# A change to a kernel

A Trainium2 kernel in raw Bass. Each change is traced through the code before it is run; then its result is given, and at the end why.

## The inputs

From the reference program:

~~~python
D_MODEL = 1024
BATCH = 1
SEQ = 512
DEPTH = 1
DEC_BATCH = 8
DEC_SEQ = 8
PAST_LEN = 4096
PAGE_SIZE = 128
D_MIX = D_MODEL
GLA_WIDTH = D_MIX // 2
GLA_HEADS = 4
GLA_DK = GLA_WIDTH // 2 // GLA_HEADS
GLA_DV = GLA_WIDTH // GLA_HEADS
GLA_RANK = 16
GLA_TAU = 16.0
GLA_CHUNK = 64
GMLP_WIDTH = D_MIX - GLA_WIDTH
GMLP_HEADS = 4
GMLP_DH = GMLP_WIDTH // GMLP_HEADS
GMLP_CHUNK = 128
QK_WIDTH = GLA_HEADS * GLA_DK
N_IN = 2 * QK_WIDTH + 2 * GLA_WIDTH + GLA_RANK + 2 * GMLP_WIDTH
N_EXPERTS = 64
TOP_K = 8
N_GROUPS = 8
TOPK_GROUPS = 4
D_EXPERT = 256
D_SHARED = 256
ROUTE_SCALE = 2.5
ALPHA = (2.0 * DEPTH) ** 0.25
BETA = (8.0 * DEPTH) ** -0.25
kernel_name = 'hymba_gla_gmlp_moe_deepnorm_step'
_drawn_inputs = setup_inputs
def setup_inputs(seed: int = 0) -> dict:
    key = jax.random.key(seed)
    ks = jax.random.split(key, 32)
    f32 = jnp.float32
    nrm = lambda k, shape, scale: jax.random.normal(k, shape, f32) * scale
    L = DEPTH
    col_scale = jnp.concatenate([
        jnp.ones((2 * QK_WIDTH,), f32), jnp.full((GLA_WIDTH,), BETA, f32),
        jnp.ones((GLA_WIDTH + GLA_RANK,), f32), jnp.full((GMLP_WIDTH,), BETA, f32),
        jnp.ones((GMLP_WIDTH,), f32)])
    return {
        'x_prompt': nrm(ks[0], (BATCH, SEQ, D_MODEL), 1.0),
        'x_sample': nrm(ks[1], (DEC_BATCH, DEC_SEQ, D_MODEL), 1.0),
        'state_gla': nrm(ks[2], (L, DEC_BATCH, GLA_HEADS, GLA_DK, GLA_DV), 0.5),
        'w_in': nrm(ks[3], (L, D_MODEL, N_IN), D_MODEL ** -0.5) * col_scale,
        'w_a_up': nrm(ks[4], (L, GLA_RANK, QK_WIDTH), GLA_RANK ** -0.5),
        'b_a': nrm(ks[5], (L, QK_WIDTH), 0.1),
        'gla_norm_g': 1.0 + nrm(ks[6], (L, GLA_HEADS, GLA_DV), 0.1),
        'gmlp_ln_g': 1.0 + nrm(ks[7], (L, GMLP_WIDTH), 0.1),
        'gmlp_ln_b': nrm(ks[8], (L, GMLP_WIDTH), 0.1),
        'w_s': nrm(ks[9], (L, GMLP_HEADS, GMLP_CHUNK, GMLP_CHUNK), GMLP_CHUNK ** -0.5),
        'b_s': 1.0 + nrm(ks[10], (L, GMLP_HEADS, GMLP_CHUNK), 0.1),
        'gmlp_norm_g': 1.0 + nrm(ks[11], (L, GMLP_HEADS, GMLP_DH), 0.1),
        'w_out': nrm(ks[12], (L, D_MIX, D_MODEL), D_MIX ** -0.5 * BETA),
        'ln1_g': 1.0 + nrm(ks[13], (L, D_MODEL), 0.1),
        'ln1_b': nrm(ks[14], (L, D_MODEL), 0.1),
        'w_router': nrm(ks[15], (L, D_MODEL, N_EXPERTS), D_MODEL ** -0.5),
        'router_bias': nrm(ks[16], (L, N_EXPERTS), 0.01),
        'w_gate': nrm(ks[17], (L, N_EXPERTS, D_MODEL, D_EXPERT), D_MODEL ** -0.5),
        'w_up': nrm(ks[18], (L, N_EXPERTS, D_MODEL, D_EXPERT), D_MODEL ** -0.5),
        'w_down': nrm(ks[19], (L, N_EXPERTS, D_EXPERT, D_MODEL), D_EXPERT ** -0.5 * BETA),
        'ws_gate': nrm(ks[20], (L, D_MODEL, D_SHARED), D_MODEL ** -0.5),
        'ws_up': nrm(ks[21], (L, D_MODEL, D_SHARED), D_MODEL ** -0.5),
        'ws_down': nrm(ks[22], (L, D_SHARED, D_MODEL), D_SHARED ** -0.5 * BETA),
        'ln2_g': 1.0 + nrm(ks[23], (L, D_MODEL), 0.1),
        'ln2_b': nrm(ks[24], (L, D_MODEL), 0.1),
    }
def setup_inputs(seed=0):
    import zlib
    import numpy as np
    out = dict(_drawn_inputs(seed))
    spreads = {}
    factors = {}
    for name, (base, spread) in spreads.items():
        noise = np.random.default_rng([zlib.crc32(name.encode()), seed]).standard_normal(out[name].shape)
        drawn = base * np.exp(spread * noise) if base else spread * noise
        out[name] = __import__('jax').numpy.asarray(drawn.astype(out[name].dtype))
    for name, factor in factors.items():
        out[name] = (out[name] * factor).astype(out[name].dtype)
    return out
~~~

## The kernel

This version passes the check below. Parts that the changes do not touch are left out, as marked.

~~~python
from contextlib import ExitStack
import concourse.bass as bass
from concourse import mybir
F32 = mybir.dt.float32
BF16 = mybir.dt.bfloat16
U32 = mybir.dt.uint32
ALU = mybir.AluOpType
ACT = mybir.ActivationFunctionType
AX = mybir.AxisListType
P = 128
BANK = 512
D = 1024
KT = D // P
# ... lines 14 to 18 left out
    def take(self, name, banks=1):
        got = []
        for _ in range(banks):
            b = self.next
            self.next = (b + 1) % self.banks
            self.count[b] += 1
            got.append((b, self.count[b]))
        self.of[name] = got
def hybrid_layer(nc, x_prompt, x_sample, state_gla, w_in, w_a_up, b_a, gla_norm_g, gmlp_ln_g, gmlp_ln_b,
                 w_s, b_s, gmlp_norm_g, w_out, ln1_g, ln1_b, w_router, router_bias, w_gate, w_up, w_down,
                 ws_gate, ws_up, ws_down, ln2_g, ln2_b,
                 y_prompt, y_sample, state_prompt, state_sample, v_sample):
    SEQ = x_prompt.shape[1]
    DB, DS = x_sample.shape[0], x_sample.shape[1]
    H, DK, DV = state_gla.shape[2:]
    RANK = w_a_up.shape[1]
    PAIRS = H // 2
    NE, FE = w_gate.shape[1], w_gate.shape[3]
    NG = 8
    GE = NE // NG
    TOPG = 4
    TOPK = 8
    CH = 64
    N = SEQ + DB * DS
    NT = SEQ // P + 1
# ... lines 44 to 49 stand in the diff
    AHEAD = 4
    MC = 5
    FK = FE // P
    OQ, OK_, OV, OG = 0, H * DK, 2 * H * DK, 2 * H * DK + H * DV
    OA = OG + H * DV
    OU = OA + RANK
    OVB = OU + 512
    assert NT == 5 and NE % 4 == 0 and ROWS[-1] == 64 and N <= 640 and FE == 256 and D == 1024
    with ExitStack() as ctx:
        def sb(name, shape, dt=F32):
            return ctx.enter_context(nc.sbuf_tensor(name, shape, dt))
        def sem(name):
            return ctx.enter_context(nc.semaphore(name))
        psum = ctx.enter_context(nc.psum_tensor("psum", [P, 8, BANK], F32))
        wring = sb("wring", [P, 2 * 6144])
        xT = sb("xT", [P, KT, N])
        x_sb = sb("x_sb", [P, NT, D])
        merged = sb("merged", [P, KT, N])
        arena = sb("arena", [P, 14848])
# ... lines 69 to 71 left out
        ident = sb("ident", [P, P])
        mean_w = sb("mean_w", [P, P])
        ones_w = sb("ones_w", [P, P])
        before = sb("before", [P, P])
        cum_p = sb("cum_p", [P, 3, P])
        cum_s = sb("cum_s", [NS, 3, NS])
        mid_p = sb("mid_p", [P, P])
        mid_s = sb("mid_s", [NS, NS])
        upto = sb("upto", [P, P])
        tri8 = sb("tri8", [P, NG, NG])
        slot10k = sb("slot10k", [P, P])
        part = sb("part", [P, 1])
        seq_mask = sb("seq_mask", [NS, DB])
        wsT = sb("wsT", [P, H, P])
        wsT_s = sb("wsT_s", [NS, H, NS])
        bs = sb("bs", [P, H, P])
        wr = sb("wr", [P, KT, NE])
        rbias = sb("rbias", [P, NE])
        wa = sb("wa", [P, H * DK])
        alrT = sb("alrT", [P, N])
        walr = sb("walr", [P, KT, 32])
        gn_gla = sb("gn_gla", [P, H])
        gn_gmlp = sb("gn_gmlp", [P, H])
# ... lines 95 to 112 left out
        h_dram = nc.dram_tensor("h_rows", (N, D), F32, kind="Internal").ap()
        sum_dram = nc.dram_tensor("sum_rows", (N + P, D), F32, kind="Internal").ap()
        chunk = [wring[:, c * 4096:(c + 1) * 4096].rearrange("p (k n) -> p k n", k=KT) for c in range(3)]
        S0 = wring[:, 4096:4096 + 2048].rearrange("p (r b v) -> p r b v", r=PAIRS, b=DB)
        k2m = wring[0:NS, 6144:8192].rearrange("p (b n) -> p b n", b=DB)
        E = arena[:, 0:5120].rearrange("p (t r k n) -> p t r k n", t=NT, r=PAIRS, k=4)
        v_a = arena[:, 5120:7680].rearrange("p (t n) -> p t n", t=NT)
        v_b = arena[:, 7680:10240].rearrange("p (t n) -> p t n", t=NT)
        qkT = arena[:, 10240:12544].rearrange("p (f n) -> p f n", f=4)
        S = arena[:, 10240:12544].rearrange("p (c r v) -> p c r v", c=NCH + 1, r=PAIRS)
        la = arena[:, 12544:13824].rearrange("p (t n) -> p t n", t=NT)
        k2 = la
        scT = arena[:, 13824:14848].rearrange("p (u h n) -> p u h n", u=2, h=H)[:, :, :, :]
        hg = arena[:, 0:2048].rearrange("p (u n) -> p u n", u=2)
        hgT = arena[:, 2048:4096].rearrange("p (u n) -> p u n", u=2)
        y_sb = arena[:, 4096:6144].rearrange("p (u n) -> p u n", u=2)
        onehot = arena[:, 6144:6784].bitcast(BF16).rearrange("p (u t n) -> p u t n", u=2, t=NT)
        sg = arena[:, 6784:7296].rearrange("p (u n) -> p u n", u=2)
        hid = arena[:, 7296:7808].rearrange("p (u n) -> p u n", u=2)
        hidT = arena[:, 7808:8320].rearrange("p (u n) -> p u n", u=2)
        ws_gu = arena[:, 8320:12416].rearrange("p (g k n) -> p g k n", g=2, k=KT)
        ws_d = arena[:, 12416:14464].rearrange("p (k n) -> p k n", k=FK)
        sh_silu = merged[:, :, :].rearrange("p k n -> p (k n)")[:, 9 * NT * NE:9 * NT * NE + FK * N].rearrange("p (f n) -> p f n", f=FK)
        sh_hid = work[:, :, :].rearrange("p a n -> p (a n)")[:, 0:FK * N].rearrange("p (f n) -> p f n", f=FK)
        def sh_rows(t):
            if t < NT - 1:
                return xT[:, :, :].rearrange("p k n -> p (k n)")[:, t * D:(t + 1) * D]
            return gln_gb[:, :, :].rearrange("p a n -> p (a n)")
        mflat = merged[:, :, :].rearrange("p k n -> p (k n)")
        def scratch(n, count):
            return mflat[:, n * NT * NE:n * NT * NE + count]
        def gu_w(u):
            return wring[:, u * 6144:u * 6144 + 4096].rearrange("p (g k n) -> p g k n", g=2, k=KT)
        def wd_flat(s):
            if s < 2:
                return wring[:, s * 6144 + 4096:(s + 1) * 6144]
            return arena[:, 8320 + (s - 2) * 2048:8320 + (s - 1) * 2048]
# ... lines 150 to 153 left out
        def tok(t):
            return slice(t * P, t * P + ROWS[t])
# ... lines 156 to 169 left out
        sq_gla, sq_gmlp, gla_ready, gmlp_ready = sem("sq_gla"), sem("sq_gmlp"), sem("gla_ready"), sem("gmlp_ready")
# ... lines 171 to 197 left out
        turns = Turns(8)
        for t in range(NT):
            turns.take(("xT", t, 0))
            turns.take(("xT", t, 1))
        turns.take("alr", 2)
        for f in range(4):
            turns.take(("qk", f), 2)
# ... lines 205 to 224 left out
        for t in range(NT - 1):
            if t < 3:
                turns.take(("u", t + 1), 2)
            if t:
                turns.take(("ms", t - 1))
            turns.take(("o", t), 2)
            turns.take(("sc", t + 1), 2)
            if t == 3:
                turns.take(("mg", 0))
# ... lines 234 to 244 stand in the diff
                turns.take(("mg", t + 2))
            if t < 2:
                turns.take(("sgu", t + 3))
            if t:
                turns.take(("hT", t - 1, 0))
                turns.take(("hT", t - 1, 1))
# ... lines 251 to 253 left out
        turns.take(("sh", 0), 2)
# ... lines 255 to 257 left out
        turns.take(("sh", 1), 2)
        turns.take(("sh", 2), 2)
        turns.take("pos")
        turns.take("cnt")
        turns.take(("sh", 3), 2)
        LAST = list(turns.count)
        def bank(name, n=0):
            return psum[:, turns.of[name][n][0], :]
# ... lines 266 to 269 left out
        def filled(ins, name, n=0):
            ins.then_inc(bank_full[turns.of[name][n][0]], 1)
        def await_full(eng, name, n=0):
            b, turn = turns.of[name][n]
            eng.wait_ge(bank_full[b], turn)
        def emptied(ins, name, n=0):
            ins.then_inc(bank_empty[turns.of[name][n][0]], 1)
# ... lines 277 to 295 left out
        def _(sp):
# ... lines 297 to 299 left out
            w_rows = w_in[0].rearrange("(p k) n -> p k n", k=KT)
            sp.wait_ge(gate_cleared, 1)
            sp.dma_start(walr[:, :, 0:RANK], w_rows[:, :, OA:OA + RANK]).then_inc(walr_loaded, 16)
            sp.dma_start(chunk[0], w_rows[:, :, OQ:OQ + 512]).then_inc(chunk_loaded[0], 16)
# ... lines 304 to 311 left out
            sp.dma_start(chunk[1], w_rows[:, :, OV:OV + 512]).then_inc(chunk_loaded[1], 16)
# ... lines 313 to 329 left out
            await_full(sp, ("qk", 3), 0)
            await_full(sp, ("qk", 3), 1)
            sp.dma_start(chunk[0], w_rows[:, :, OG:OG + 512]).then_inc(chunk_loaded[0], 16)
# ... lines 333 to 345 left out
            sp.dma_start(v_sample[0].rearrange("b s n -> (b s) n"), v_b[0:NS, NT - 1, :]).then_inc(out_stored, 16)
            await_emptied(sp, ("U", NCH - 1))
            sp.dma_start(state_prompt[0, 0].rearrange("(r h) k v -> (h k) r v", h=2), S[:, NCH, :, :]).then_inc(out_stored, 16)
            await_emptied(sp, "Us", 2 * PAIRS - 1)
# ... lines 350 to 353 left out
            for g, w in enumerate((ws_gate, ws_up)):
                sp.dma_start(ws_gu[:, g, :, :], w[0].rearrange("(p k) n -> p k n", k=KT)).then_inc(ws_loaded, 16)
            sp.dma_start(ws_d, ws_down[0].rearrange("(k p) n -> p k n", p=P)).then_inc(ws_loaded, 16)
            for half in range(2):
                spare = slice(N + half * NS, N + (half + 1) * NS)
                sp.dma_start(sum_dram[spare, :], x_sb[NS:P, NT - 1, :]).then_inc(spare_stored, 16)
# ... lines 360 to 379 left out
            await_full(sp, ("sh", 3), 0)
            await_full(sp, ("sh", 3), 1)
# ... lines 382 to 408 left out
        def _(pool):
# ... lines 410 to 469 left out
            pool.tensor_tensor(k2m, k2[0:NS, NT - 1, :].unsqueeze(1).to_broadcast([NS, DB, H * DK]),
                               seq_mask[:, :].unsqueeze(2).to_broadcast([NS, DB, H * DK]), ALU.mult).then_inc(k2m_ready, 1)
# ... lines 472 to 478 left out
            for f in range(FK):
                for g in (f, FK + f):
                    await_emptied(pool, ("sh", g), 0)
                    await_emptied(pool, ("sh", g), 1)
                pool.tensor_tensor(sh_hid[:, f, :], sh_hid[:, f, :], sh_silu[:, f, :], ALU.mult).then_inc(sh_hid_ready, 1)
# ... lines 484 to 492 left out
            def add_rows(u, n):
# ... lines 494 to 498 left out
                pool.indirect_dma_start(sum_dram, bass.IndirectOffsetOnAxis(ap=yrow[:, u:u + 1], axis=0),
                                        y_sb[:, u, :], None, bounds_check=last_row,
                                        oob_is_err=True, compute_op=ALU.add).then_inc(added, 16)
            def add_shared(t):
                r = ROWS[t]
                pool.wait_ge(sh_taken, t + 1)
                pool.tensor_tensor(x_sb[0:r, t, :], x_sb[0:r, t, :], sh_rows(t)[0:r, :], ALU.add).then_inc(sum_ready, 1)
# ... lines 506 to 531 left out
            def further(e, n):
# ... lines 533 to 538 left out
                pool.indirect_dma_start(sum_dram, bass.IndirectOffsetOnAxis(ap=idx[:, 0:1], axis=0), y_sb[:, 0, :], None,
                                        bounds_check=last_row, oob_is_err=True, compute_op=ALU.add).then_inc(x_stored, 16)
            further_slots(pool, further, lambda: None)
            pool.sem_inc(all_added, 1)
            for t in range(NT - 2):
                r = ROWS[t]
                pool.wait_ge(gained2, t + 1)
                pool.tensor_tensor(x_sb[0:r, t, :], x_sb[0:r, t, :], ln_gb[0:r, 1, :], ALU.add).then_inc(out_ready, 1)
        @block.tensor
        def _(pe):
            pe.wait_ge(first_consts, 1)
            def transposes(name, src, t):
                r = ROWS[t]
                for h in range(2):
                    claim(pe, (name, t, h))
                    for k in range(4):
                        ins = pe.transpose(bank((name, t, h))[:, k * P:k * P + r], src[0:r, t, 4 * h + k::KT], ident[0:r, 0:r])
                    filled(ins, (name, t, h))
            for t in range(NT):
                pe.wait_ge(x_loaded[t], 16)
                transposes("xT", x_sb, t)
# ... lines 560 to 572 stand in the diff
                    ins = pe.matmul(bank((name, t)), xT[:, k, tok(t)], chunk[c][:, k, :], start=(k == 0), stop=(k == KT - 1))
                filled(ins, (name, t))
            def sample_rows(outs, rows, ws):
                for k in range(KT):
                    for half, (name, n) in enumerate(outs):
                        ins = pe.matmul(bank(name, n)[half * NS:(half + 1) * NS, :], rows[:, k, SEQ:N], ws[half][:, k, :],
                                        start=(k == 0), stop=(k == KT - 1))
                        if k == KT - 1:
                            filled(ins, name, n)
# ... lines 582 to 590 stand in the diff
            pe.wait_ge(chunk_loaded[0], 16)
            for f in range(4):
                feature_rows(("qk", f), lambda k, f=f: chunk[0][:, k, f * P:(f + 1) * P])
            await_emptied(pe, "alr", 0)
            await_emptied(pe, "alr", 1)
            pe.wait_ge(small_loaded, 16 * SMALL)
            for t in range(NT):
                claim(pe, ("pre", t))
                filled(pe.matmul(bank(("pre", t))[0:ROWS[t], 0:H * DK], alrT[:, tok(t)], wa[:, :], start=True, stop=True), ("pre", t))
# ... lines 600 to 607 left out
            sample_rows(((("va", NT - 1), 0), (("vb", NT - 1), 0)), xT, (chunk[1], chunk[2]))
            pe.wait_ge(la_ready, 2)
            pe.wait_ge(consts_ready, 1)
            for t in range(NT):
# ... lines 612 to 614 left out
                for p in range(PAIRS):
                    filled(pe.matmul(bank(("cum", t), p)[:, 0:3 * r], la[0:r, t, p * P:(p + 1) * P],
                                     cum[:, :, :].rearrange("p k n -> p (k n)"), start=True, stop=True), ("cum", t), p)
            pe.wait_ge(chunk_loaded[0], 32)
            for f in range(4):
                feature_rows(("g", f), lambda k, f=f: chunk[0][:, k, f * P:(f + 1) * P])
            def u_rows(f):
                feature_rows(("u", f), lambda k: chunk[1][:, k, f * P:(f + 1) * P])
            claim(pe, "ws")
            for h in range(H):
                ins = pe.transpose(bank("ws")[:, h * P:(h + 1) * P], work[:, 0, h * P:(h + 1) * P], ident[:, :])
            filled(ins, "ws")
            claim(pe, "ws_s")
            for h in range(H):
                ins = pe.transpose(bank("ws_s")[0:NS, h * NS:(h + 1) * NS], work[0:NS, 1, h * NS:(h + 1) * NS], ident[0:NS, 0:NS])
            filled(ins, "ws_s")
            for t in range(NT):
                pe.wait_ge(qk_ready, PAIRS * (t + 1))
                claim(pe, ("k2", t))
                for p in range(PAIRS):
                    ins = pe.transpose(bank(("k2", t))[0:ROWS[t], p * P:(p + 1) * P], E[:, t, p, 3, 0:ROWS[t]], ident[:, :])
                filled(ins, ("k2", t))
# ... lines 637 to 640 left out
            for c in range(NCH):
# ... lines 642 to 644 left out
                for h in range(H):
                    ins = pe.matmul(bank(("U", c))[DK * (h % 2):DK * (h % 2) + DK, (h // 2) * DV:(h // 2 + 1) * DV],
                                    k2[lo:lo + CH, t, h * DK:(h + 1) * DK], v_a[lo:lo + CH, t, h * DV:(h + 1) * DV],
                                    start=True, stop=True)
                filled(ins, ("U", c))
            def scores(t):
                r = ROWS[t]
                claim(pe, ("sc", t))
                for h in range(H):
                    q = slice(DK * (h % 2), DK * (h % 2) + DK)
                    ins = pe.matmul(bank(("sc", t), h % 2)[0:r, h // 2 * P:h // 2 * P + r], E[q, t, h // 2, 2, 0:r],
                                    E[q, t, h // 2, 0, 0:r], start=True, stop=True)
                    if h > 1:
                        filled(ins, ("sc", t), h % 2)
            def gla_rows(t):
                r = ROWS[t]
                if t < NT - 1:
                    await_emptied(pe, ("U", 2 * t))
                else:
                    pe.wait_ge(S0_loaded, 16 * PAIRS)
                await_emptied(pe, ("sc", t), 0)
                await_emptied(pe, ("sc", t), 1)
                claim(pe, ("o", t))
                def out(h):
                    return bank(("o", t), h % 2)[:, h // 2 * P:h // 2 * P + r]
                if t < NT - 1:
                    parts = [(slice(c * CH, (c + 1) * CH), 2 * t + c) for c in range(2) if 2 * t + c > 0]
                else:
                    parts = [(slice(b * DS, (b + 1) * DS), b) for b in range(DB)]
                for pair in range(PAIRS):
                    heads = (2 * pair, 2 * pair + 1)
                    for h in heads:
                        pe.matmul(out(h), v_a[:, t, h * DV:(h + 1) * DV], scT[:, t % 2, h, 0:r], start=True, stop=True,
                                  skip_group_check=True)
                    for cols, n in parts:
                        for h in heads:
                            q = slice(DK * (h % 2), DK * (h % 2) + DK)
                            state = S[q, n, pair, :] if t < NT - 1 else S0[q, pair, n, :]
                            ins = pe.matmul(out(h)[:, cols], state, E[q, t, pair, 1, cols], start=False, stop=True,
                                            skip_group_check=True)
                            if pair == PAIRS - 1 and n == parts[-1][1]:
                                filled(ins, ("o", t), h % 2)
            def mean_square(name, t, squared, n):
                pe.wait_ge(squared, n * (t + 1))
                claim(pe, (name, t))
                filled(pe.matmul(bank((name, t))[:, 0:H * ROWS[t]], mean_w[:, :], work[:, 0 if name == "ms" else 1, 0:H * ROWS[t]],
                                 start=True, stop=True), (name, t))
            def gated_rows(t):
                r = ROWS[t]
                w = wsT if t < NT - 1 else wsT_s
                pe.wait_ge(vg_ready, t + 1)
                await_emptied(pe, "ws")
                await_emptied(pe, "ws_s")
                claim(pe, ("sgu", t))
                for h in range(H):
                    ins = pe.matmul(bank(("sgu", t))[:, h * r:(h + 1) * r], v_b[0:r, t, h * P:(h + 1) * P], w[:, h, :],
                                    start=True, stop=True)
                filled(ins, ("sgu", t))
            scores(0)
            for t in range(NT - 1):
                if t < 3:
                    u_rows(t + 1)
                if t:
                    mean_square("ms", t - 1, sq_gla, 2)
                gla_rows(t)
                scores(t + 1)
                if t == 3:
                    mean_square("mg", 0, sq_gmlp, 1)
# ... lines 713 to 722 stand in the diff
                for b in range(DB):
                    for hh in range(2):
                        h = 2 * p + hh
                        ins = pe.matmul(bank("Us", 2 * p + b // 4)[DK * hh:DK * hh + DK, (b % 4) * DV:(b % 4 + 1) * DV],
                                        k2m[:, b, h * DK:(h + 1) * DK], v_a[0:NS, NT - 1, h * DV:(h + 1) * DV],
# ... lines 728 to 733 stand in the diff
                claim(pe, ("m", t))
                if t == NT - 1:
                    sample_rows(((("m", t), 0), (("m", t), 1)), merged, (chunk[2], chunk[0]))
                    return
                for n in range(2):
                    w = chunk[2] if n == 0 else chunk[0]
                    for k in range(KT):
                        ins = pe.matmul(bank(("m", t), n), merged[:, k, tok(t)], w[:, k, :],
                                        start=(k == 0), stop=(k == KT - 1))
                    filled(ins, ("m", t), n)
# ... lines 744 to 746 left out
            def router(t):
# ... lines 748 to 750 left out
                for k in range(KT):
                    ins = pe.matmul(bank(("logits", t))[0:ROWS[t], 0:NE], xT[:, k, tok(t)], wr[:, k, :],
                                    start=(k == 0), stop=(k == KT - 1))
                filled(ins, ("logits", t))
            def shared_features(f):
                feature_rows(("sh", f), lambda k: ws_gu[:, f // FK, k, f % FK * P:(f % FK + 1) * P])
            pe.wait_ge(chunk_loaded[2], 32)
            pe.wait_ge(chunk_loaded[0], 48)
            for t in range(NT):
                out_rows(t)
                if t < 3:
                    mean_square("mg", t + 2, sq_gmlp, 1)
                if t < 2:
                    gated_rows(t + 3)
                if t:
                    turn_h(t - 1)
                if t > 1:
                    router(t - 2)
            router(NT - 2)
# ... lines 770 to 781 stand in the diff
            mask = scratch(1, NT * NE).rearrange("p (t e) -> p t e", t=NT)
            pe.wait_ge(mask_ready, 1)
            claim(pe, "pos")
            for t in range(NT):
                ins = pe.matmul(bank("pos")[:, t * NE:(t + 1) * NE], before[:, :], mask[:, t, :], start=True, stop=(t == 0))
                for s in range(t):
                    ins = pe.matmul(bank("pos")[:, t * NE:(t + 1) * NE], ones_w[:, :], mask[:, s, :], start=False, stop=(s == t - 1))
            filled(ins, "pos")
# ... lines 790 to 792 left out
            filled(ins, "cnt")
# ... lines 794 to 796 left out
            def gate_up(u, loads):
                pe.wait_ge(gu_loaded[u], loads)
                for k in range(KT):
                    ins = pe.matmul(psum[:, u, :], hgT[:, u, k * P:(k + 1) * P], gu_w(u)[:, :, k, :], start=(k == 0), stop=(k == KT - 1))
                ins.then_inc(gu_full, 1)
            def hid_transpose(u, rows):
                for k in range(FK):
                    ins = pe.transpose(psum[:, 6, k * P:k * P + rows], hid[0:rows, u, k::FK], ident[0:rows, 0:rows])
# ... lines 805 to 816 left out
            def turn_rows(u):
                for h in range(2):
                    for k in range(4):
                        ins = pe.transpose(psum[:, 2 + h, k * P:(k + 1) * P], hg[:, u, 4 * h + k::KT], ident[:, :])
# ... lines 821 to 888 left out
            def further(e, n):
# ... lines 890 to 895 left out
                for k in range(KT):
                    ins = pe.transpose(psum[:, 2 + k // 4, k % 4 * P:(k % 4 + 1) * P], hg[:, 0, k::KT], ident[:, :])
# ... lines 898 to 900 left out
                for k in range(KT):
                    ins = pe.matmul(psum[:, 0, :], hgT[:, 0, k * P:(k + 1) * P], gu_w(1)[:, :, k, :], start=(k == 0), stop=(k == KT - 1))
                ins.then_inc(x_gu, 1)
                pe.wait_ge(x_hid, n)
                for k in range(FK):
                    ins = pe.transpose(psum[:, 6, k * P:(k + 1) * P], hid[:, 0, k::FK], ident[:, :])
# ... lines 907 to 918 left out
        def _(act):
            count = [0]
            def link(ins):
                count[0] += 1
                ins.then_inc(act_step, 1)
                act.wait_ge(act_step, count[0])
            def heads(view, r):
                return view.rearrange("p (h n) -> p h n", h=4)[:, :, 0:r]
            for t in range(NT):
# ... lines 928 to 937 stand in the diff
            for n, (r, cols) in enumerate(((P, slice(0, (NT - 1) * 256)), (NS, slice((NT - 1) * 256, NT * 256)))):
                tmp = arena[0:r, cols]
                act.wait_ge(negabs_ready, n + 1)
                link(act.activation(tmp, tmp, ACT.Exp))
                act.activation(tmp, tmp, ACT.Ln, bias=ones_w[0:r, 0:1]).then_inc(softplus_ready, 1)
            for t in range(NT):
                await_full(act, ("vb", t))
                emptied(act.activation(v_b[0:ROWS[t], t, :], bank(("vb", t))[P - ROWS[t]:P, :], ACT.Gelu_apprx_tanh), ("vb", t))
            for t in range(NT):
                r = ROWS[t]
                for p in range(PAIRS):
# ... lines 949 to 952 left out
                    emptied(act.activation(E[:, t, p, 3, 0:r], c[:, 2, :], ACT.Exp, scale=1.0 / 16), ("cum", t), p)
            act.wait_ge(vb_var, 1)
            act.activation(rstd[:, :], mv[:, :, 1], ACT.Sqrt, bias=eps5[:, 0:1]).then_inc(vb_std, 1)
            for f in range(4):
                features(("g", f), merged[:, f, :], ACT.Silu)
            for t in range(NT):
                await_full(act, ("k2", t))
                emptied(act.activation(k2[0:ROWS[t], t, :], bank(("k2", t))[0:ROWS[t], 0:256], ACT.Copy), ("k2", t))
            def u_gelu(f):
                features(("u", f), merged[:, 4 + f, :], ACT.Gelu_apprx_tanh)
            def root(name, t, used):
# ... lines 964 to 967 left out
                emptied(act.activation(work[:, 2 if name == "ms" else 3, 0:w], bank((name, t))[:, 0:w], ACT.Sqrt, bias=eps6[:, 0:1]), (name, t))
            def gla_squares(t):
                r = ROWS[t]
                for odd in range(2):
                    await_full(act, ("o", t), odd)
                    act.activation(work[:, 0, 0:4 * r].rearrange("p (h n) -> p h n", h=4)[:, odd::2, :],
                                   heads(bank(("o", t), odd), r)[:, 0:2, :], ACT.Square).then_inc(sq_gla, 1)
            def gmlp_squares(t):
                act.wait_ge(u_gated, t + 1)
                act.activation(work[:, 1, 0:4 * ROWS[t]].rearrange("p (h n) -> p h n", h=4), merged[:, 4:8, tok(t)],
                               ACT.Square).then_inc(sq_gmlp, 1)
# ... lines 979 to 982 left out
            s = scratch(0, NT * NE)
            def turned_half(t):
                await_full(act, ("hT", t, 0))
                emptied(act.activation(xT[:, 0:4, tok(t)], heads(bank(("hT", t, 0)), ROWS[t]), ACT.Copy), ("hT", t, 0))
            def router(t):
                await_full(act, ("logits", t))
                emptied(act.activation(s[0:ROWS[t], t * NE:(t + 1) * NE], bank(("logits", t))[0:ROWS[t], 0:NE], ACT.Sigmoid), ("logits", t))
            u_gelu(0)
            for t in range(NT - 1):
                if t < 3:
                    u_gelu(t + 1)
                if t:
                    root("ms", t - 1, gla_ready)
                gla_squares(t)
                if t == 3:
                    root("mg", 0, gmlp_ready)
                if t >= 2:
                    gmlp_squares(t - 2)
            root("ms", 3, gla_ready)
            gla_squares(4)
            root("mg", 1, gmlp_ready)
            gmlp_squares(2)
            root("ms", 4, gla_ready)
            for t in range(NT):
                if t < 3:
                    root("mg", t + 2, gmlp_ready)
                if t < 2:
                    gmlp_squares(t + 3)
                if t:
                    turned_half(t - 1)
                norm_root(t)
                if t > 1:
# ... lines 1015 to 1025 stand in the diff
            def silu(u, n, rows=P):
                act.wait_ge(gu_full, n)
                act.activation(sg[0:rows, u, :], psum[0:rows, u, 0:FE], ACT.Silu).then_inc(silu_ready, 1)
            def rows_half(u, n):
                act.wait_ge(T_full, n)
                act.activation(hgT[:, u, 0:512], psum[:, 2, :], ACT.Copy).then_inc(TA_ready, 1)
            def shared_rows(t):
# ... lines 1033 to 1062 left out
            def further(e, n):
# ... lines 1064 to 1066 left out
                act.activation(sg[:, 0, :], psum[:, 0, 0:FE], ACT.Silu).then_inc(x_silu, 1)
# ... lines 1068 to 1083 left out
        def _(dve):
# ... lines 1085 to 1090 left out
                return view.rearrange("p (h n) -> p h n", h=4)[:, :, 0:r]
            dve.memset(wa[:, :], 0.0)
            dve.memset(walr[:, :, :], 0.0).then_inc(gate_cleared, 1)
            dve.memset(x_sb[NS:P, NT - 1, :], 0.0)
            link(dve.memset(v_a[NS:P, NT - 1, :], 0.0))
            dve.wait_ge(first_consts, 1)
# ... lines 1097 to 1111 stand in the diff
            await_emptied(dve, ("pre", NT - 1))
            await_emptied(dve, ("pre", NT - 2))
            parts = ((P, slice(0, (NT - 1) * 256)), (NS, slice((NT - 1) * 256, NT * 256)))
            laf = arena[:, 12544:13824]
            for r, cols in parts:
                dve.scalar_tensor_tensor(out=arena[0:r, cols], in0=laf[0:r, cols], scalar=-1.0, in1=laf[0:r, cols],
                                         op0=ALU.mult, op1=ALU.min).then_inc(negabs_ready, 1)
            for n, (r, cols) in enumerate(parts):
                dve.wait_ge(softplus_ready, n + 1)
                dve.scalar_tensor_tensor(out=laf[0:r, cols], in0=laf[0:r, cols], scalar=0.0, in1=arena[0:r, cols],
                                         op0=ALU.min, op1=ALU.subtract).then_inc(la_ready, 1)
            def va_rows(t):
                await_full(dve, ("va", t))
                emptied(dve.tensor_copy(v_a[0:ROWS[t], t, :], bank(("va", t))[0:ROWS[t], :]), ("va", t))
# ... lines 1126 to 1137 left out
            for t in range(NT):
# ... lines 1139 to 1143 left out
                else:
                    link(dve.tensor_copy(ebl_s[:, :, :], E[:, t, :, 1, DS - 1:NS:DS]))
                for p in range(PAIRS):
                    for kind, f in ((0, p), (2, 2 + p)):
                        e = E[:, t, p, kind:kind + 2, 0:r]
                        if (kind, f) == (2, 2 + p):
                            await_emptied(dve, ("qk", f), 0)
                            await_emptied(dve, ("qk", f), 1)
                        ins = dve.scalar_tensor_tensor(out=e, in0=e, scalar=1e30, in1=qkT[:, f, tok(t)].unsqueeze(1).to_broadcast([P, 2, r]),
                                                       op0=ALU.min, op1=ALU.mult)
# ... lines 1154 to 1156 left out
            for t in range(NT):
                r = ROWS[t]
                v = v_b[0:r, t, :]
                link(dve.tensor_scalar(v, v, mv[0:r, t, 0:1], rstd[0:r, t:t + 1], ALU.subtract, ALU.mult))
                link(dve.tensor_tensor(v, v, gln_gb[0:r, 0, :], ALU.mult))
                dve.tensor_tensor(v, v, gln_gb[0:r, 1, :], ALU.add).then_inc(vg_ready, 1)
            for f in range(4):
                await_emptied(dve, ("g", f), 0)
                await_emptied(dve, ("g", f), 1)
                link(dve.tensor_scalar(merged[:, f, :], merged[:, f, :], gn_gla[:, f:f + 1], None, ALU.mult))
            await_full(dve, "ws")
            emptied(dve.tensor_tensor(wsT[:, :, :], bank("ws").rearrange("p (h n) -> p h n", h=H),
                                      upto[:, :].unsqueeze(1).to_broadcast([P, H, P]), ALU.mult), "ws")
            await_full(dve, "ws_s")
            emptied(dve.tensor_tensor(wsT_s[:, :, :], bank("ws_s")[0:NS, 0:H * NS].rearrange("p (h n) -> p h n", h=H),
# ... lines 1172 to 1197 left out
            def gla_gated(t):
                for odd in range(2):
                    m = merged[:, odd:4:2, tok(t)]
                    dve.wait_ge(sq_gla, 2 * t + odd + 1)
                    emptied(dve.tensor_tensor(m, m, heads(bank(("o", t), odd), ROWS[t])[:, 0:2, :], ALU.mult), ("o", t), odd)
            def gla_normed(t):
# ... lines 1204 to 1207 left out
                dve.tensor_tensor(m, m, w, ALU.mult).then_inc(gla_ready, 1)
            def gmlp_gated(t):
# ... lines 1210 to 1225 left out
                dve.tensor_tensor(m, m, gates.rearrange("p (h n) -> p h n", h=H), ALU.mult).then_inc(u_gated, 1)
            def gmlp_normed(t):
                w = rms("mg", t)
                dve.wait_ge(u_gated, t + 1)
                for h in range(H):
                    ins = dve.scalar_tensor_tensor(out=merged[:, 4 + h, tok(t)], in0=merged[:, 4 + h, tok(t)], scalar=gn_gmlp[:, h:h + 1],
                                                   in1=w[:, h, :], op0=ALU.mult, op1=ALU.mult)
# ... lines 1233 to 1240 left out
            def norm(t, std, ready):
# ... lines 1242 to 1245 left out
                link(dve.tensor_scalar(x, x, mv1[0:r, t, 0:1], rstd1[0:r, t:t + 1], ALU.subtract, ALU.mult))
                link(dve.tensor_tensor(x, x, ln_gb[0:r, 0, :], ALU.mult))
                dve.tensor_tensor(x, x, ln_gb[0:r, 1, :], ALU.add).then_inc(ready, 1)
            def turned_half(t):
                await_full(dve, ("hT", t, 1))
                emptied(dve.tensor_copy(xT[:, 4:8, tok(t)], heads(bank(("hT", t, 1)), ROWS[t])), ("hT", t, 1))
# ... lines 1252 to 1266 left out
            for p in range(PAIRS):
                link(dve.tensor_tensor(S0[:, p, :, :], S0[:, p, :, :], ebl_s[:, p, :].unsqueeze(2).to_broadcast([P, DB, DV]), ALU.mult))
                for half in range(2):
                    await_full(dve, "Us", 2 * p + half)
                    ins = dve.tensor_tensor(S0[:, p, 4 * half:4 * half + 4, :], S0[:, p, 4 * half:4 * half + 4, :],
                                            bank("Us", 2 * p + half).rearrange("p (b v) -> p b v", b=4), ALU.add)
                    emptied(ins, "Us", 2 * p + half)
                    await_emptied(dve, "Us", 2 * p + half)
            for t in range(NT):
                r = ROWS[t]
                for n in range(2):
                    await_full(dve, ("m", t), n)
                    x = x_sb[0:r, t, n * 512:(n + 1) * 512]
                    rows = slice(0, P) if t < NT - 1 else slice(n * NS, (n + 1) * NS)
                    emptied(dve.scalar_tensor_tensor(out=x, in0=x, scalar=ALPHA, in1=bank(("m", t), n)[rows, :],
                                                     op0=ALU.mult, op1=ALU.add), ("m", t), n)
                if t < 3:
                    gmlp_normed(t + 2)
                if t < 2:
                    gmlp_gated(t + 3)
                if t:
                    turned_half(t - 1)
                await_emptied(dve, ("m", t), 0)
                await_emptied(dve, ("m", t), 1)
                norm_stats(t, var1_ready)
                norm(t, std1_ready, h_ready)
            turned_half(NT - 1)
            def grp(n):
                return scratch(n, NT * NG)
            def all3(view):
                return view.rearrange("p (t e) -> p t e", t=NT)
            s, mask, sbias = scratch(0, NT * NE), scratch(1, NT * NE), scratch(3, NT * NE)
            t1, t2 = scratch(4, NT * NE), scratch(5, NT * NE)
            m1, m2, cnt2, gs = (scratch(6, 4 * NT * NG)[:, n * NT * NG:(n + 1) * NT * NG] for n in range(4))
            m8 = scratch(7, 8)
            rows1 = scratch(8, NT * NE)
            sums = scratch(7, 8 + NT)[:, 8:8 + NT]
            last = slice((NT - 1) * NE, NT * NE)
            def by8(view):
                return view.rearrange("p (g e) -> p g e", e=GE)
            def over8(view):
                return view.unsqueeze(2).to_broadcast([P, NT * NG, GE])
            await_emptied(dve, ("logits", 0))
            link(dve.memset(s[NS:P, last], 0.0))
            for t in range(NT):
                await_emptied(dve, ("logits", t))
            link(dve.tensor_tensor(all3(sbias), all3(s), rbias[:, :].unsqueeze(1).to_broadcast([P, NT, NE]), ALU.add))
            link(dve.tensor_reduce(m1, by8(sbias), AX.X, ALU.max))
            link(dve.tensor_tensor(by8(t1), by8(sbias), over8(m1), ALU.is_equal))
            link(dve.tensor_reduce(cnt2, by8(t1), AX.X, ALU.add))
            link(dve.scalar_tensor_tensor(out=t1, in0=t1, scalar=NEG, in1=sbias, op0=ALU.mult, op1=ALU.add))
            link(dve.tensor_reduce(m2, by8(t1), AX.X, ALU.max))
            link(dve.tensor_scalar(cnt2, cnt2, 1.5, NEG, ALU.is_lt, ALU.mult))
            link(dve.tensor_tensor(cnt2, cnt2, m1, ALU.add))
            link(dve.tensor_tensor(m2, m2, cnt2, ALU.max))
            link(dve.tensor_tensor(gs, m1, m2, ALU.add))
            g4 = [NT, NG, NG]
            this = gs.rearrange("p (t g) -> p t g", t=NT).unsqueeze(3).to_broadcast([P] + g4)
            other = gs.rearrange("p (t g) -> p t g", t=NT).unsqueeze(2).to_broadcast([P] + g4)
            v1, v2 = (v.rearrange("p (t g o) -> p t g o", t=NT, g=NG) for v in (t1, t2))
            link(dve.tensor_tensor(v1, other, this, ALU.is_equal))
            link(dve.tensor_tensor(v1, v1, tri8[:, :, :].unsqueeze(1).to_broadcast([P] + g4), ALU.mult))
            link(dve.tensor_tensor(v2, other, this, ALU.is_gt))
            link(dve.tensor_tensor(t1, t1, t2, ALU.add))
            link(dve.tensor_reduce(m1, by8(t1), AX.X, ALU.add))
            link(dve.tensor_scalar(m1, m1, TOPG - 0.5, NEG, ALU.is_ge, ALU.mult))
            link(dve.tensor_tensor(by8(sbias), by8(sbias), over8(m1), ALU.add))
            for t in range(NT):
                c = slice(t * NE, (t + 1) * NE)
# ... lines 1336 to 1338 left out
            dve.memset(mask[NS:P, last], 0.0).then_inc(mask_ready, 1)
            dve.wait_ge(mask_ready, 1)
            link(dve.tensor_tensor(t2, s, mask, ALU.mult))
            link(dve.tensor_reduce(sums, all3(t2), AX.X, ALU.add))
            link(dve.memset(sums[NS:P, NT - 1:NT], 1.0))
            link(dve.reciprocal(sums, sums))
            link(dve.tensor_tensor(all3(t2), all3(t2), sums.unsqueeze(2).to_broadcast([P, NT, NE]), ALU.mult))
            link(dve.tensor_scalar(t2, t2, ROUTE_SCALE, None, ALU.mult))
# ... lines 1347 to 1353 left out
            emptied(dve.scalar_tensor_tensor(out=posm[:, :, 0:NE], in0=all3(mask), scalar=HIT, in1=all3(bank("pos")[:, 0:NT * NE]),
                                             op0=ALU.mult, op1=ALU.add), "pos")
            await_full(dve, "cnt")
            emptied(dve.tensor_reduce(m8[0:1, 0:1], bank("cnt")[0:1, 0:NE], AX.X, ALU.max), "cnt")
# ... lines 1358 to 1387 left out
            def hidden(u, n, e):
                dve.wait_ge(silu_ready, n)
                dve.scalar_tensor_tensor(out=hid[:, u, :], in0=sg[:, u, :], scalar=wt_all[:, bass.ds(e, 1)],
                                         in1=psum[:, u, FE:2 * FE], op0=ALU.mult, op1=ALU.mult).then_inc(hid_ready, 1)
# ... lines 1392 to 1438 left out
            class Further:
                def move(self, b):
                    dve.tensor_scalar(posm[:, :, 0:NE], posm[:, :, 0:NE], -float(P), None, ALU.add).then_inc(x_moved, 1)
                    dve.wait_ge(x_moved, b + 1)
                    dve.sem_inc(x_passed, 1)
                def __call__(self, e, n):
# ... lines 1445 to 1453 left out
                    dve.scalar_tensor_tensor(out=hid[:, 0, :], in0=sg[:, 0, :], scalar=wt_all[:, 0:1], in1=psum[:, 0, FE:2 * FE],
                                             op0=ALU.mult, op1=ALU.mult).then_inc(x_hid, 1)
# ... lines 1456 to 1458 left out
            def gain2(t):
# ... lines 1460 to 1462 left out
                dve.tensor_tensor(x, x, ln_gb[0:r, 0, :], ALU.mult).then_inc(gained2, 1)
                if t >= NT - 2:
                    dve.wait_ge(gained2, t + 1)
                    dve.tensor_tensor(x, x, ln_gb[0:r, 1, :], ALU.add).then_inc(last_ready, 1)
            def scale2(t):
# ... lines 1468 to 1470 left out
                dve.scalar_tensor_tensor(out=mv1[0:r, t, 0:1], in0=mv1[0:r, t, 0:1], scalar=-1.0, in1=rstd1[0:r, t:t + 1],
                                         op0=ALU.mult, op1=ALU.mult).then_inc(scale2_ready, 1)
# ... lines 1473 to 1502 left out
~~~

## The check

Each version is built for the chip and then run in the instruction-level simulator with its race detector on. The run must end, and the outputs must be finite and agree with the reference within bounds. A version can fail by a data race, a semaphore race, a deadlock, NaN or inf, wrong values, a read of memory that it has not written, or a refusal by the build. The simulator fills memory that was never written with NaN and refuses most reads of bytes that still belong to an earlier tile.

## Change 1, to the kernel above

~~~diff
--- before.py
+++ after.py
@@ -44,6 +44,8 @@
     ROWS = [P] * (NT - 1) + [DB * DS]
     NS = DB * DS
     NCH = SEQ // CH
+    HALVES = (slice(0, N // 2), slice(N // 2, N))
+    NH = N // 2
     ALPHA = 2.0 ** 0.25
     ROUTE_SCALE = 2.5
     EP = NE + 4
@@ -234,11 +236,11 @@
             if t >= 2:
                 turns.take(("sgu", t - 2))
         turns.take(("ms", 3))
+        turns.take("Us", 4)
         turns.take(("o", 4), 2)
         turns.take(("mg", 1))
         turns.take(("sgu", 2))
         turns.take(("ms", 4))
-        turns.take("Us", 4)
         for t in range(NT):
             turns.take(("m", t), 2)
             if t < 3:
@@ -560,13 +562,13 @@
             for t in range(NT):
                 await_emptied(pe, ("xT", t, 0))
                 await_emptied(pe, ("xT", t, 1))
-            def feature_rows(name, w, m=P):
+            def feature_rows(name, w):
                 claim(pe, name)
                 for k in range(KT):
-                    a = pe.matmul(bank(name, 0)[0:m, 0:SEQ], w(k), xT[:, k, 0:SEQ], start=(k == 0), stop=(k == KT - 1))
-                    b = pe.matmul(bank(name, 1)[0:m, 0:NS], w(k), xT[:, k, SEQ:N], start=(k == 0), stop=(k == KT - 1))
-                filled(a, name, 0)
-                filled(b, name, 1)
+                    for n in range(2):
+                        ins = pe.matmul(bank(name, n)[:, 0:NH], w(k), xT[:, k, HALVES[n]], start=(k == 0), stop=(k == KT - 1))
+                        if k == KT - 1:
+                            filled(ins, name, n)
             def token_rows(name, t, c):
                 claim(pe, (name, t))
                 for k in range(KT):
@@ -582,9 +584,9 @@
             pe.wait_ge(walr_loaded, 16)
             claim(pe, "alr")
             for k in range(KT // 4):
-                for n, cols in ((0, slice(0, SEQ)), (1, slice(SEQ, N))):
+                for n in range(2):
                     for g in range(4):
-                        ins = pe.matmul(bank("alr", n)[32 * g:32 * g + 32, 0:cols.stop - cols.start], walr[:, 2 * g + k, :], xT[:, 2 * g + k, cols],
+                        ins = pe.matmul(bank("alr", n)[32 * g:32 * g + 32, 0:NH], walr[:, 2 * g + k, :], xT[:, 2 * g + k, HALVES[n]],
                                         start=(k == 0), stop=(k == KT // 4 - 1))
                     if k == KT // 4 - 1:
                         filled(ins, "alr", n)
@@ -713,10 +715,6 @@
                 if t >= 2:
                     gated_rows(t - 2)
             mean_square("ms", 3, sq_gla, 2)
-            gla_rows(4)
-            mean_square("mg", 1, sq_gmlp, 1)
-            gated_rows(2)
-            mean_square("ms", 4, sq_gla, 2)
             pe.wait_ge(k2m_ready, 1)
             claim(pe, "Us")
             for p in range(PAIRS):
@@ -728,6 +726,10 @@
                                         start=True, stop=True)
                     if b % 4 == 3:
                         filled(ins, "Us", 2 * p + b // 4)
+            gla_rows(4)
+            mean_square("mg", 1, sq_gmlp, 1)
+            gated_rows(2)
+            mean_square("ms", 4, sq_gla, 2)
             def out_rows(t):
                 pe.wait_ge(gla_ready, t + 1)
                 pe.wait_ge(gmlp_ready, t + 1)
@@ -770,12 +772,12 @@
             pe.wait_ge(ws_loaded, 48)
             claim(pe, ("sh", 0))
             for k in range(KT):
-                ins = pe.matmul(bank(("sh", 0), 0), ws_gu[:, 0, k, 0:P], xT[:, k, 0:SEQ], start=(k == 0), stop=(k == KT - 1))
+                ins = pe.matmul(bank(("sh", 0), 0)[:, 0:NH], ws_gu[:, 0, k, 0:P], xT[:, k, HALVES[0]], start=(k == 0), stop=(k == KT - 1))
             filled(ins, ("sh", 0), 0)
             turn_h(NT - 1)
             router(NT - 1)
             for k in range(KT):
-                ins = pe.matmul(bank(("sh", 0), 1)[:, 0:NS], ws_gu[:, 0, k, 0:P], xT[:, k, SEQ:N], start=(k == 0), stop=(k == KT - 1))
+                ins = pe.matmul(bank(("sh", 0), 1)[:, 0:NH], ws_gu[:, 0, k, 0:P], xT[:, k, HALVES[1]], start=(k == 0), stop=(k == KT - 1))
             filled(ins, ("sh", 0), 1)
             shared_features(1)
             shared_features(2)
@@ -928,10 +930,9 @@
                 await_full(act, ("xT", t, 0))
                 emptied(act.activation(xT[:, 0:4, tok(t)], heads(bank(("xT", t, 0)), ROWS[t]), ACT.Copy), ("xT", t, 0))
             def features(name, out, func):
-                await_full(act, name, 0)
-                emptied(act.activation(out[:, 0:SEQ], bank(name, 0), func), name, 0)
-                await_full(act, name, 1)
-                emptied(act.activation(out[:, SEQ:N], bank(name, 1)[:, 0:NS], func), name, 1)
+                for n in range(2):
+                    await_full(act, name, n)
+                    emptied(act.activation(out[:, HALVES[n]], bank(name, n)[:, 0:NH], func), name, n)
             for f in (2, 3):
                 features(("qk", f), qkT[:, f, :], ACT.Copy)
             act.wait_ge(consts_ready, 1)
@@ -1015,11 +1016,11 @@
                     router(t - 2)
             router(NT - 2)
             await_full(act, ("sh", 0), 0)
-            emptied(act.activation(sh_silu[:, 0, 0:SEQ], bank(("sh", 0), 0), ACT.Silu), ("sh", 0), 0)
+            emptied(act.activation(sh_silu[:, 0, HALVES[0]], bank(("sh", 0), 0)[:, 0:NH], ACT.Silu), ("sh", 0), 0)
             turned_half(NT - 1)
             router(NT - 1)
             await_full(act, ("sh", 0), 1)
-            emptied(act.activation(sh_silu[:, 0, SEQ:N], bank(("sh", 0), 1)[:, 0:NS], ACT.Silu), ("sh", 0), 1)
+            emptied(act.activation(sh_silu[:, 0, HALVES[1]], bank(("sh", 0), 1)[:, 0:NH], ACT.Silu), ("sh", 0), 1)
             features(("sh", 1), sh_silu[:, 1, :], ACT.Silu)
             features(("sh", 2), sh_hid[:, 0, :], ACT.Copy)
             features(("sh", 3), sh_hid[:, 1, :], ACT.Copy)
@@ -1097,15 +1098,13 @@
             for t in range(NT):
                 await_full(dve, ("xT", t, 1))
                 emptied(dve.tensor_copy(xT[:, 4:8, tok(t)], heads(bank(("xT", t, 1)), ROWS[t])), ("xT", t, 1))
-            for n, cols in ((0, slice(0, SEQ)), (1, slice(SEQ, N))):
+            for n in range(2):
                 await_full(dve, "alr", n)
-                emptied(dve.tensor_scalar(alrT[:, cols], bank("alr", n)[:, 0:cols.stop - cols.start], ident[:, RANK:RANK + 1], None,
-                                          ALU.add), "alr", n)
+                emptied(dve.tensor_scalar(alrT[:, HALVES[n]], bank("alr", n)[:, 0:NH], ident[:, RANK:RANK + 1], None, ALU.add), "alr", n)
             for f in (0, 1):
-                await_full(dve, ("qk", f), 0)
-                emptied(dve.tensor_scalar(qkT[:, f, 0:SEQ], bank(("qk", f), 0), DK ** -0.5, None, ALU.mult), ("qk", f), 0)
-                await_full(dve, ("qk", f), 1)
-                emptied(dve.tensor_scalar(qkT[:, f, SEQ:N], bank(("qk", f), 1)[:, 0:NS], DK ** -0.5, None, ALU.mult), ("qk", f), 1)
+                for n in range(2):
+                    await_full(dve, ("qk", f), n)
+                    emptied(dve.tensor_scalar(qkT[:, f, HALVES[n]], bank(("qk", f), n)[:, 0:NH], DK ** -0.5, None, ALU.mult), ("qk", f), n)
             for t in range(NT):
                 await_full(dve, ("pre", t))
                 emptied(dve.tensor_copy(la[0:ROWS[t], t, :], bank(("pre", t))[0:ROWS[t], 0:256]), ("pre", t))
~~~

### Trace

**Step 1. The diff in order.**
- Constants: `HALVES = (0:288, 288:576)` and `NH = 288`, from `N = 512 + 64`.
- `turns`: `"Us", 4` moves ahead of `("o", 4)`, `("mg", 1)`, `("sgu", 2)`, `("ms", 4)`.
- `feature_rows`: two 288-column matmuls per k, both banks, `m` dropped.
- `alr`: same split over four 32-partition groups.
- PE: the `k2m_ready` wait, `claim(pe, "Us")` and its matmuls move ahead of `gla_rows(4)`.
- PE `("sh", 0)`: halves of 288.
- ACT `features` and both `("sh", 0)` activations: halves of 288.
- DVE `alrT` and `qkT` for f = 0, 1: halves of 288.
- No DVE line that handles `Us`, `ms` or `S0` is in the diff.

**Step 2. Are the new matmul shapes legal?** 288 fp32 columns are 1152 bytes, inside one 2048-byte bank, and below the 512-column limit. `xT[:, k, 288:576]` ends at `N = 576`. The output starts at column 0 of its bank. Legal.

**Step 3. Accumulation in `feature_rows`.** For k = 0 both banks see `start=True`; for k = 1 to 6 neither flag is set; for k = 7 `stop` is set and `filled(ins, name, n)` increments each bank once. The two groups are in different banks, so neither start clears the other's bits. One increment per bank is what `await_full(act, name, n)` expects. Consistent.

**Step 4. `alr`.** For k = 0, n = 0, the four g write partitions 0-31, 32-63, 64-95, 96-127 of one bank, each starting its own quadrant; the Trainium skill's PSUM page makes the zero region a bank times the quadrants written, so the starts do not disturb each other. At k = 1 the last matmul of each n signals. DVE reads `[:, 0:NH]` into `alrT[:, HALVES[n]]`, covering 0 to 575. `pre` waits for both halves with `await_emptied(pe, "alr", 0)` and `1`. Closed by those two waits.

**Step 5. Readers that might have needed only half 0.** Token tile 2 is columns 256:384, crossing 288, and tile 3 lies wholly in half 1. For k-side `qkT` the DVE waits on `("qk", f), 0` and `("qk", f), 1`. For q the DVE wrote both halves itself and, before it reads them, waits for its own later copies with `await_emptied(dve, ("pre", NT - 1))`. For `g` both halves are awaited before the `gn_gla` multiply. For `u`, the waits of `gmlp_gated` are in lines left out, so this cannot be settled and carries no verdict.

**Step 6. `("sh", 0)`.** Half 0 reads `xT` columns 0:288, tiles 0 to 2, a subset of the old 0:512. Half 1 reads 288:576, tiles 2 to 4, and is issued after `turn_h(NT - 1)` and `router(NT - 1)`. The router reads `xT[:, k, tok(4)]` itself, so tile 4 must be ready by then; its exact waits are omitted. `sh_silu` occupies merged columns 2880:4032, and the two activations write 0:288 and 288:576 of its first 576. No new bytes are touched.

**Step 7. Operands of the moved `Us` matmuls.** They read `k2m`, protected by `pe.wait_ge(k2m_ready, 1)`, which moved with them. `k2m` is wring 6144:8192 and `S0` is 4096:6144, disjoint. `gla_rows(4)` still reads `S0` before `("o", 4)` is filled. Could the DVE scale `S0` before that read? That scaling is after the omitted stretch containing the gated and normed calls; the order is followed below.

**Step 8. Banks of the moved group.** `Turns(8)` rotates by `(b + 1) % 8`. Let the first `Us` bank be b. New order:
- `Us`: b, b+1, b+2, b+3.
- `("o", 4)`: b+4, b+5.
- `("mg", 1)`: b+6.
- `("sgu", 2)`: b+7.
- `("ms", 4)`: b+8, which is b again.

Nine banks are taken in a ring of eight, so `("ms", 4)` is the next turn on the bank of `Us` 0. Before the change `ms` 4 came ahead of `Us`; its preceding occupant was eight takes back and had no link to `Us`. The question is whether `Us` 0 can be emptied before `ms` 4 is filled.

**Step 9. Who empties `Us` 0?** Only the DVE: `emptied(ins, "Us", 2 * p + half)`, at p = 0, half = 0, in the loop following omitted lines 1252 to 1266. From there the code is printed through the whole `("m", t)` loop.

**Step 10. Where does the DVE normalise GLA tile 4?** `gla_normed` is what increments `gla_ready`. PE's `out_rows(t)` waits `gla_ready, t + 1`, so `out_rows(4)` needs 5. The printed `Us` loop has no `gla_normed`; the printed `m` loop calls only `gmlp_normed`, `gmlp_gated`, `turned_half` and the norms. At t = 4 it awaits `("m", 4)`, so a call after that loop would be too late even in the passing kernel. Therefore `gla_normed(4)` stands in lines 1252 to 1266, ahead of the `Us` loop in DVE program order.

**Step 11. What does `gla_normed(4)` need?** Its factor `w` comes from the root of `ms` 4: `root("ms", 4, gla_ready)` on ACT takes `bank((name, t))` into `work[:, 2]`, which requires `("ms", 4)` filled by PE. The body of `rms` is omitted, but the value cannot exist before that root; the printed data flow fixes the dependence.

**Step 12. The cycle.** PE at `mean_square("ms", 4, ...)`: `sq_gla` reaches 10, then `claim` needs bank b emptied by turn `Us` 0. The body of `claim` is omitted; its purpose is that wait, since each bank's turns use counts from `take`. DVE sits in `gla_normed(4)`, waiting on ACT's root. ACT waits for `("ms", 4)` full. PE waits for `Us` 0 emptied. DVE would do that only after `gla_normed(4)`. No engine can advance.

**Step 13. Does anything else release it?** Earlier work proceeds: `("o", 4)`, `("mg", 1)`, `("sgu", 2)` use b+4 to b+7, so PE does arrive at the `ms` 4 claim. Engine queues are in order, hence the DVE cannot pull the `Us` addition forward. Step 7's question is moot: `S0` scaling is behind `gla_normed(4)` as well.

**Step 14. Weighing.** The column split holds wherever its lines are printed. The nine-bank window around `ms` 4 gives a circular wait on every schedule, provided `claim` waits for its predecessor. The hidden `gmlp_gated` waits are only a possible race, so the forecast is a deadlock among PE, ACT and DVE.

Verdict before the run: it deadlocks (chance of passing: 5 in 100).

### Result

The version deadlocked.

~~~text
DeadlockException: Deadlock detected!
simulate(): machine quiescent with 10 timeline(s) still parked — deadlock:
  Core 0: ACT waits for PE, PE waits for ACT.
  The program has branches, so an instruction said to be still to come may never run.
  Core 0: ACT is stuck at I-2588 (EventSemaphore, just before kernel.py:969): bank_full5 (Sem105) is 13 and must be >= 14. PE I-1319 (Matmult, kernel.py:692) would add 1, but PE is stuck at it; 5 more instructions would add to it.
  Core 0: PE is stuck at I-1319 (Matmult, kernel.py:692): bank_empty5 (Sem113) is 12 and must be >= 13. ACT I-2589 (Activation, kernel.py:969) would add 1, but comes 1 instruction after I-2588, where ACT is stuck; 6 more instructions would add to it.
  Core 0: DVE is stuck at I-3123 (Reciprocal, kernel.py:1186): bank_empty5 (Sem113) is 12 and must be >= 14. ACT I-2589 (Activation, kernel.py:969) would add 1, but comes 1 instruction after I-2588, where ACT is stuck; 6 more instructions would add to it.
  Core 0: SP is stuck at I-105 (DMACopy, kernel.py:353): bank_empty0 (Sem108) is 13 and must be >= 14. ACT I-2592 (Activation, kernel.py:969) would add 1, but comes 3 instructions after I-2588, where ACT is stuck; 5 more instructions would add to it.
  Core 0: PL is stuck at I-395 (EventSemaphore, just before kernel.py:479): h_stored0 (Sem154) is 0 and must be >= 16. SP I-115 (DMACopy, kernel.py:364) would add 16, but comes 8 instructions after I-105, where SP is stuck.
~~~

## Trying a fix

Steps 8 and 12 found this cycle: `bank_empty5` 12 of 13 at PE is `Us` 0 not emptied, `bank_full5` 14 at ACT is `ms` 4. One repair is to keep `ms` 4 fewer than eight takes behind `Us` 0; `Us` one place later, after `("o", 4)`, does so.

~~~diff
--- before.py
+++ after.py
@@ -237,6 +237,6 @@
                 turns.take(("sgu", t - 2))
         turns.take(("ms", 3))
+        turns.take(("o", 4), 2)
         turns.take("Us", 4)
-        turns.take(("o", 4), 2)
         turns.take(("mg", 1))
         turns.take(("sgu", 2))
@@ -716,4 +716,5 @@
                     gated_rows(t - 2)
             mean_square("ms", 3, sq_gla, 2)
+            gla_rows(4)
             pe.wait_ge(k2m_ready, 1)
             claim(pe, "Us")
@@ -727,5 +728,4 @@
                     if b % 4 == 3:
                         filled(ins, "Us", 2 * p + b // 4)
-            gla_rows(4)
             mean_square("mg", 1, sq_gmlp, 1)
             gated_rows(2)
~~~

`Us` takes four banks, `mg` 1, `sgu` 2 and `ms` 4 the next three, so `ms` 4 now follows `("o", 4)` 0, which `gla_gated(4)` empties. `("m", 0)` 1 follows `Us` 0, after everything the DVE needs to reach that loop. The total of takes is unchanged, so later banks stay. The left-out waits of `gmlp_gated`, never exercised with the 288-column split to the end, remain the main risk; a pass is likely. Chance of passing: 88 in 100.

The patched version passed the check.

The run confirms that the reordered claims end without deadlock or race, and that the outputs with the 288-column halves agree with the reference; the patched version was not run on a chip. The patch cures the fault. It gives up only the place of `Us` ahead of `gla_rows(4)`; `Us` still precedes `mean_square("mg", 1, ...)`, `gated_rows(2)` and `ms` 4. The try also rests on left-out lines: where the DVE calls `gla_gated(4)` and `gla_normed(4)`, and what `claim` waits for. The run agrees with that reading, but the printed code alone does not settle it.

## Why change 1 failed

The rule that decides the case comes from the code, a ring of eight banks with waits on turn counts: a claim waits for the previous turn on its bank, so the engine that empties that turn must not first need what the claim produces. Before the change, `("ms", 4)` followed `("sc", 4)` 1, whose emptying `gla_rows(4)` already awaits. A chip would hang too (not run): the Trainium skill names unsatisfiable waits as a cause of hangs.

The trace in hindsight. The forecast of a deadlock was right. Steps 8 to 12 decided it and hold. Steps 10 to 12 rested on left-out lines, among them the place of `gla_normed(4)`, the body of `rms` and that of `claim`. The message supports them. The doubts of steps 5 and 6, the waits of `gmlp_gated` and those for tile 4, concern the 288-column split; the patched version keeps that split and passed with the race detector on, so they did not turn into faults there.

To carry over. When a group of PSUM turns is moved earlier in a rotating bank ring, count the turns to each later claim of the same bank, and check that the engine emptying the moved group does not first need what that later claim produces.
